# A change to a kernel

A Trainium2 kernel in raw Bass. Each change is traced through the code before it is run; then its result is given, and at the end why.

## The inputs

From the reference program:

~~~python
D_MODEL = 1024
BATCH = 1
SEQ = 256
DEPTH = 2
N_HEADS = 16
QK_NOPE_DIM = 64
QK_ROPE_DIM = 32
QK_DIM = QK_NOPE_DIM + QK_ROPE_DIM
V_HEAD_DIM = 64
Q_LORA_RANK = 384
KV_LORA_RANK = 256
ROPE_THETA = 10000.0
Q_BLOCK = 128
HYENA_WIDTH = 1024
HYENA_ORDER = 2
SHORT_CONV_WIDTH = 3
FILTER_EMB_DIM = 33
FILTER_HIDDEN = 64
DECAY_TARGET = 1e-2
FAST_DECAY_PCT = 0.3
SLOW_DECAY_PCT = 1.5
N_EXPERTS = 16
EC_CAPACITY_FACTOR = 2
EXPERT_FF = 1408
N_BRANCHES = 2
RMS_EPS = 1e-6
COL_Q = 0
COL_KV = COL_Q + Q_LORA_RANK
COL_KROPE = COL_KV + KV_LORA_RANK
COL_HYENA = COL_KROPE + QK_ROPE_DIM
COL_GATE = COL_HYENA + (HYENA_ORDER + 1) * HYENA_WIDTH
IN_COLS = COL_GATE + N_BRANCHES * D_MODEL
kernel_name = "hybrid_mla_hyena_ec_moe_encoder"
~~~

The reference program's inputs, by name, type and shape:

~~~text
x: float32 [1, 256, 1024]
norm1_w: float32 [2, 1024]
w_in: float32 [2, 1024, 5792]
q_a_norm_w: float32 [2, 384]
w_q_b: float32 [2, 384, 1536]
kv_a_norm_w: float32 [2, 256]
w_kv_b: float32 [2, 256, 2048]
q_norm_w: float32 [2, 96]
k_norm_w: float32 [2, 96]
short_conv_w: float32 [2, 3, 3072]
short_conv_b: float32 [2, 3072]
filt_w1: float32 [2, 33, 64]
filt_b1: float32 [2, 64]
filt_freq1: float32 [2, 64]
filt_w2: float32 [2, 64, 64]
filt_b2: float32 [2, 64]
filt_freq2: float32 [2, 64]
filt_w3: float32 [2, 64, 2048]
filt_skip: float32 [2, 2, 1024]
w_attn_branch: float32 [2, 1024, 1024]
w_hyena_branch: float32 [2, 1024, 1024]
w_out: float32 [2, 1024, 1024]
norm2_w: float32 [2, 1024]
router_w: float32 [2, 1024, 16]
expert_w_gate: float32 [2, 16, 1024, 1408]
expert_w_up: float32 [2, 16, 1024, 1408]
expert_w_down: float32 [2, 16, 1408, 1024]
~~~

## The kernel

This version passes the check below. Parts that the changes do not touch are left out, as marked.

~~~python
from contextlib import ExitStack
import concourse.bass as bass
from concourse import mybir
F32 = mybir.dt.float32
ALU = mybir.AluOpType
ACT = mybir.ActivationFunctionType
AX = mybir.AxisListType
ds = bass.ds
P = 128
D, S, DEPTH = 1024, 256, 2
SB, DB = S // P, D // P
NH, NOPE, ROPE, VD = 16, 64, 32, 64
QK = NOPE + ROPE
HALF = ROPE // 2
QR, KVR = 384, 256
LAT = QR + ROPE + KVR
QB, KVB = QR // P, KVR // P
E, FF = 16, 1408
CAP = 2 * S // E
GROUP = P // CAP
NG = E // GROUP
CT = P // CAP
FB = 3
FT = FB * P
NF_TILES = FF // P
TILES = [[FB * j + b for j in range(CT) if FB * j + b < NF_TILES] for b in range(FB)]
QW = [min(FT, FF - FT * j) for j in range(CT)]
ROWS_LAST = CAP * len(TILES[FB - 1])
NF = 384
HW = 512
EPS = 1e-6
FREE = 1
X_FREE = 3
UNIT = DB * 512
NU, RING, RING_UNITS = 17, 5, 14
SLOT_AT = (0, 4096, 9984, 14080, 18176)
SLOT = DB * FF
M1AT = 8192
M2AT = M1AT + DB * LAT
IA = 6
UP_TAIL = IA - (DB - IA)
A_COLS = IA * FF
GBU = 2 * SLOT - A_COLS
SPARE = NF_TILES * D + A_COLS - 12 * 1024 - DB * S - 3072 + 1280
def unit_slot(n):
    return (n + 4) % RING
def uT_block(b):
    return b // 4 % 3 * DB + b // 12 * 4 + b % 4
UNITS_IN_SLOT = [sum(unit_slot(n) == s for n in range(RING_UNITS)) for s in range(RING)]
C_ID = 0
C_COS = P
C_SIN = C_COS + SB * HALF
C_IOTA = C_SIN + SB * HALF
C_ONES = C_IOTA + P
C_EPS = C_ONES + 1
C_SUM = C_EPS + 1
C_F = C_SUM + E
C_IF = C_F + NF
C_FEAT = C_IF + 4 * P
C_N = C_FEAT + S
NK = NF // 4
KSC = QR + KVR
TWO_PI = 6.283185307179586
TWO_PI_PARTS = (6.28125, 0.0019350051879882812, 3.0199159795074593e-07)
ROUND = 12582912.0
PI_BELOW = 3.1415925
V_N1, V_QA, V_KVA = 0, DB, DB + QB
V_CW = V_KVA + KVB
V_CB = V_CW + 3 * 24
V_SKIP = V_CB + 24
V_FB1 = V_SKIP + 16
V_N = V_FB1 + 4
W_N2, W_RT = 0, DB
EP = 32
W_N = DB + DB * EP
def build(nc, x, vecs, fvecs, qkw_in, consts_in, decay_in, w_lat, w_q_b, units_in,
          filt12, filt3, w_ga, w_gbu, w_down, out):
    with ExitStack() as ctx:
        def sb(name, cols):
            return ctx.enter_context(nc.sbuf_tensor(name, [P, cols], F32))
        def sem(name):
            return ctx.enter_context(nc.semaphore(name))
        ring = sb("ring", 2 * SLOT)
        region = sb("region", 12 * 1024 + SPARE + DB * S + 3072)
        R = region[:, 0:12 * 1024]
        aT_t = region[:, 12 * 1024 + SPARE:12 * 1024 + SPARE + DB * S]
        W = region[:, 12 * 1024 + SPARE + DB * S:12 * 1024 + SPARE + DB * S + 3072]
        xt = sb("x", SB * D)
        xnT_t = sb("xnT", DB * S)
        uT_t = sb("uT", 24 * S)
# ... lines 91 to 95 left out
        ps_t = ctx.enter_context(nc.psum_tensor("ps", [P, 8, 512], F32))
        def bank(b, n=512, off=0, rows=P, row0=0):
            return ps_t[row0:row0 + rows, b, off:off + n]
# ... lines 99 to 102 left out
        uT = uT_t[:, :].rearrange("p (c s) -> p c s", s=S)
        aT = aT_t[:, :].rearrange("p (i s) -> p i s", s=S)
# ... lines 105 to 116 left out
        spec = R[:, 0:8192].rearrange("p (n b c) -> p n b c", n=2, b=4)
        z_t = R[:, 8192:10240].rearrange("p (h b c) -> p h b c", h=2, b=SB)
        ab = R[0:NK, 10240:12288].rearrange("p (k c) -> p k c", k=4)
# ... lines 120 to 126 left out
        terms = W[0:NK, 0:2048].rearrange("p (k c) -> p k c", k=4)
        yf = region[0:NK, 12 * 1024:12 * 1024 + 2048].rearrange("p (k c) -> p k c", k=4)
# ... lines 129 to 169 left out
        pos_flat = uT_t[:, 5440:5440 + SB * E]
        sg = [ring[:, M1AT + i * 512:M1AT + (i + 1) * 512] for i in range(3)]
        sg += [region[:, 12 * 1024 + 2048 + i * 512:12 * 1024 + 2560 + i * 512] for i in range(3)]
        sg += [W[:, 2048 + i * 512:2560 + i * 512] for i in range(2)]
        m1 = ring[:, M1AT:M2AT].rearrange("p (i c) -> p i c", i=DB)
        m2 = ring[:, M2AT:M2AT + QB * NH * QK].rearrange("p (i c) -> p i c", i=QB)
        def unit(n):
            if n >= RING_UNITS:
                return R[:, (n - RING_UNITS) * UNIT:(n - RING_UNITS + 1) * UNIT]
            a = SLOT_AT[unit_slot(n)]
            return ring[:, a:a + UNIT]
        def unit8(n):
            return unit(n).rearrange("p (i c) -> p i c", i=DB)
        wkv = unit(0).rearrange("p (i c) -> p i c", i=KVB)
        wg_a = (ring[:, GBU:2 * SLOT], region[:, NF_TILES * D:NF_TILES * D + A_COLS])
        wg_b = ring[:, 0:SLOT - A_COLS]
        wg = [[a[:, i * FF:(i + 1) * FF] for i in range(IA)] + [wg_b[:, i * FF:(i + 1) * FF] for i in range(DB - IA)]
              for a in wg_a]
        wgbu = ring[:, 0:GBU]
        wu = [ring[:, SLOT - A_COLS + i * FF:SLOT - A_COLS + (i + 1) * FF] for i in range(DB)]
        wd = R[:, 0:NF_TILES * D].rearrange("p (r d) -> p r d", r=NF_TILES)
        names = """one_dve consts_in dft_in vec_in fvec_in qkw_in filt_in decay_in wqb_in wgbu_in wu_tail_in out_done
        norm1_rms r_dve r2_dve xT_psum xw_dve xw_act r_psum xnT_dve lat_psum lat_rms lat_ready latT_psum latT_dve latT_act
        filt_psum arg_dve sin_act q_psum q_act kv_psum kv_dve ksq_act qkss_dve qkrms_act qw_pool kw_pool rqk_dve qkr_pool qkw_scaled qk_ready
        proj_psum conv_act conv_dve
        qkT_psum qkT_act score_psum max_dve exp_act p_dve pT_psum pT_dve pv_psum oT_act
        f3_psum h_dve habs_act habs_pool dft_psum hsum_psum hodd_act spec_dve
        zT_psum z_act zf_psum odd_act b_dve b_pool prod_dve yf_dve y_psum post_dve
        gate_psum branch_psum sig_act merged_dve
        wout_psum xmid_dve norm2_rms xn2_act xn2T_psum xn2T_dve xn2T_act lgT_psum lgT_dve lg_psum lmax_dve lexp_act
        aff_dve affT_psum pos_dve pos_psum
        pick_dve xs_psum xs_dve gsel_dve gselT_psum gselT_act gate_a gate_done up_done sil_act hid_dve hT_psum hT_dve
        o_psum o_act o_dve y2_psum x_dve""".split()
        s = {n: sem(n) for n in names}
        x_in = [sem(f"x_in{t}") for t in range(SB)]
        wlat_in = [sem(f"wlat_in{k}") for k in range(2)]
        wd_in = [sem(f"wd_in{b}") for b in range(3)]
        wga_in = [sem(f"wga_in{i}") for i in range(2)]
        unit_in = [sem(f"unit_in{i}") for i in range(RING)]
        late_in = [sem(f"late_in{i}") for i in range(NU - RING_UNITS)]
        block = ctx.enter_context(nc.Block())
        @block.sync
        def _(sp):
            for L in range(DEPTH):
                def unit_is_used(n):
                    if n == 0:
                        sp.wait_ge(s["kv_psum"], (L + 1) * 8)
                    elif n < 7:
                        sp.wait_ge(s["proj_psum"], L * 24 + 4 * n)
                    elif n < 11:
                        sp.wait_ge(s["gate_psum"], L * 8 + (4 if n < 9 else 8))
                    elif n < 15:
                        sp.wait_ge(s["branch_psum"], L * 8 + (4 if n < 13 else 8))
                    else:
                        sp.wait_ge(s["wout_psum"], L * 4 + 2 * (n - 14))
                if L == 0:
                    for t in range(SB):
                        sp.dma_start(x3[:, t], x[0, t * P:(t + 1) * P]).then_inc(x_in[t], 16)
                else:
                    sp.wait_ge(s["post_dve"], L * 4 + FREE)
                    sp.dma_start(vec[:, :], vecs[L]).then_inc(s["vec_in"], 16)
                sp.wait_ge(s["up_done"], L * E + FREE)
                for k in range(2):
                    cols = slice(DB * LAT // 2 * k, DB * LAT // 2 * (k + 1))
# ... lines 234 to 238 left out
                if L == 0:
                    sp.dma_start(cst[:, C_F:C_N], consts_in[:, C_F:C_N]).then_inc(s["dft_in"], 16)
                sp.wait_ge(s["xs_dve"], L * NG + FREE)
                sp.dma_start(fvec[:, :], fvecs[L]).then_inc(s["fvec_in"], 16)
                def load_gate_a(e):
                    sp.dma_start(wg_a[e % 2], w_ga[L * E + e]).then_inc(wga_in[e % 2], 16)
                def load_gate_b_up(e):
                    sp.dma_start(wgbu, w_gbu[L * E + e]).then_inc(s["wgbu_in"], 16)
                def load_gate_b_up_first(k):
                    cols = (slice(0, SLOT_AT[2]), slice(SLOT_AT[2], GBU))[k]
                    sp.dma_start(wgbu[:, cols], w_gbu[L * E, :, cols]).then_inc(s["wgbu_in"], 16)
                def load_gate_b_up_last(e):
                    for cols, arrived in ((slice(0, A_COLS), "wgbu_in"), (slice(A_COLS, 2 * SLOT - A_COLS), "wu_tail_in")):
                        sp.dma_start(wgbu[:, cols], w_gbu[L * E + e, :, cols]).then_inc(s[arrived], 16)
                def load_down(e):
                    sp.dma_start(R[:, 0:NF_TILES * D], w_down[L * E + e]).then_inc(wd_in[0], 16)
                def load_down_block(e, b, arrived):
                    cols = slice(CT * D * b, CT * D * b + len(TILES[b]) * D)
                    sp.dma_start(R[:, cols], w_down[L * E + e, :, cols]).then_inc(arrived, 16)
                for n in range(2, RING_UNITS):
                    if n == 3:
                        sp.wait_ge(s["q_psum"], (L + 1) * 6)
                    if n >= RING:
                        unit_is_used(n - RING)
                    sp.dma_start(unit(n), units_in[L, n]).then_inc(unit_in[unit_slot(n)], 16)
                for k, (reader, count) in enumerate((("prod_dve", 2), ("prod_dve", 4), ("yf_dve", 4))):
                    sp.wait_ge(s[reader], L * 4 + count)
                    sp.dma_start(unit(RING_UNITS + k), units_in[L, RING_UNITS + k]).then_inc(late_in[k], 16)
                unit_is_used(9)
                unit_is_used(10)
                load_gate_a(0)
                unit_is_used(11)
                unit_is_used(12)
                sp.wait_ge(s["merged_dve"], L * 8 + 3)
                load_gate_b_up_first(0)
                unit_is_used(13)
                load_gate_b_up_first(1)
                for b in range(FB):
# ... lines 277 to 281 left out
                for e in range(1, E):
                    if e < E - 1:
                        sp.wait_ge(s["gate_a"], L * E + e)
                        load_gate_a(e + 1)
                    sp.wait_ge(s["up_done"], L * E + e + FREE)
                    (load_gate_b_up if e < E - 1 else load_gate_b_up_last)(e)
                    sp.wait_ge(s["o_psum"], L * E + e + FREE)
                    if e < E - 1:
                        load_down(e)
                    else:
                        for b in range(FB):
                            load_down_block(e, b, wd_in[b])
# ... lines 294 to 297 left out
        def _(pool):
            for L in range(DEPTH):
                pool.wait_ge(s["qkw_scaled"], L + 1)
                for b in range(SB):
                    pool.wait_ge(s["q_act"], L * 6 + 3 * (b + 1))
                    nc.gpsimd.tensor_tensor(
                        q4[:, b], q4[:, b], qkw[:, 0:QK].unsqueeze(1).to_broadcast([P, NH, QK]),
                        ALU.mult).then_inc(s["qw_pool"], 1)
                for b in range(SB):
                    pool.wait_ge(s["ksq_act"], L * 2 + b + 1)
                    nc.gpsimd.tensor_tensor(
                        k4[:, b, :, 0:NOPE], k4[:, b, :, 0:NOPE],
                        qkw[:, QK:QK + NOPE].unsqueeze(1).to_broadcast([P, NH, NOPE]),
                        ALU.mult).then_inc(s["kw_pool"], 1)
                pool.drain()
                pool.wait_ge(s["rqk_dve"], L + 1)
                nc.gpsimd.tensor_tensor(
                    q4[:, 1], q4[:, 1], rqk[:, NH:2 * NH].unsqueeze(2).to_broadcast([P, NH, QK]),
                    ALU.mult).then_inc(s["qkr_pool"], 1)
                nc.gpsimd.tensor_tensor(
                    k4[:, 1, :, 0:NOPE], k4[:, 1, :, 0:NOPE],
                    rqk[:, 3 * NH:4 * NH].unsqueeze(2).to_broadcast([P, NH, NOPE]),
                    ALU.mult).then_inc(s["qkr_pool"], 1)
                for it in range(4):
                    pool.wait_ge(s["habs_act"], L * 4 + it + 1)
                    nc.gpsimd.tensor_tensor(habs[:, 0:HW], habs[:, 0:HW], habs[:, HW:2 * HW],
                                            ALU.add).then_inc(s["habs_pool"], 1)
                for it in range(4):
                    n, c = it // 2, it % 2
                    hb = [spec[0:NK, n, 2 + f, c * HW:(c + 1) * HW] for f in range(2)]
                    for f in range(2):
                        pool.wait_ge(s["b_dve"], L * 8 + 2 * it + f + 1)
                        nc.gpsimd.tensor_tensor(terms[:, 2 + f], ab[:, 2 + f], hb[f], ALU.mult)
                        m = nc.gpsimd.tensor_tensor(ab[:, 2 + f], ab[:, 2 + f], hb[1 - f], ALU.mult)
                    m.then_inc(s["b_pool"], 1)
        @block.tensor
        def _(pe):
            mm = nc.tensor.matmul
            tp = nc.tensor.transpose
            def unit_arrived(L, n):
                if n >= RING_UNITS:
                    pe.wait_ge(late_in[n - RING_UNITS], 16 * (L + 1))
                else:
                    pe.wait_ge(unit_in[unit_slot(n)], 16 * (L * UNITS_IN_SLOT[unit_slot(n)] + n // RING + 1))
            for n in ("gate_done", "up_done", "o_psum"):
                pe.sem_inc(s[n], FREE)
            for L in range(DEPTH):
                pe.wait_ge(s["consts_in"], 16)
                for k in range(4):
                    t, c = k // 2, k % 2
                    if L == 0:
                        pe.wait_ge(x_in[t], 16)
                    else:
                        pe.wait_ge(s["x_dve"], L * E * 4 + X_FREE - 3 + k)
                    for i in range(4 * c, 4 * c + 4):
# ... lines 353 to 355 left out
                def xw_arrived(i):
                    if i == 4:
                        pe.wait_ge(s["xw_dve"], L + 1)
                    else:
                        pe.wait_ge(s["xw_act"], 3 * L + (1, 2, None, 3)[i // 2])
                for t in range(SB):
# ... lines 362 to 379 left out
                def next_block():
                    b = next(blocks)
                    n, j = 1 + b // 4, b % 4
                    if j == 0:
                        unit_arrived(L, n)
                    if b >= 2:
                        pe.wait_ge(s["conv_dve"], L * 24 + b - 1)
                    half_block(b, 0)
                    def rest():
                        half_block(b, 1).then_inc(s["proj_psum"], 1)
                    return rest
                def half_block(b, k):
                    n, j = 1 + b // 4, b % 4
                    for i in range(4 * k, 4 * k + 4):
                        m = mm(bank(b % 2, S), unit8(n)[:, i, j * P:(j + 1) * P], xnT[:, i],
                               start=i == 0, stop=i == DB - 1)
                    return m
# ... lines 397 to 412 left out
                for g in range(6):
# ... lines 414 to 420 left out
                    if g == 1:
                        pe.wait_ge(s["consts_in"], 16)
                        pe.wait_ge(s["sin_act"], 2 * L + 1)
                        mm(bank(7, S), w12[:, 64:64 + P], h1T, start=True, stop=True).then_inc(s["filt_psum"], 1)
                unit_arrived(L, 0)
                for g in range(8):
# ... lines 427 to 436 left out
                gates = iter([(i, g) for i in range(DB) for g in range(2)])
                def next_gates():
                    i, g = next(gates)
                    if i % 4 == 0:
                        n = 7 + 2 * (i // 4) + g
                        unit_arrived(L, n)
                    if i >= 2 and g == 0:
                        pe.wait_ge(s["sig_act"], L * 8 + i)
                    gate_product(i, g, bank(7 if i else 2, S, g * S))
                def gate_product(i, g, dst):
                    for k in range(DB):
                        m = mm(dst, unit8(7 + 2 * (i // 4) + g)[:, k, i % 4 * P:(i % 4 + 1) * P], xnT[:, k],
                               start=k == 0, stop=k == DB - 1)
                    if g == 1:
                        m.then_inc(s["gate_psum"], 1)
# ... lines 452 to 496 left out
                pe.wait_ge(s["oT_act"], (L + 1) * (NH // 2))
                def filter_time(it):
                    n, c = it // 2, it % 2
                    if it == 0:
                        pe.wait_ge(s["sin_act"], 2 * L + 2)
                    else:
                        pe.wait_ge(s["h_dve"], L * 4 + it)
                    for t in range(SB):
                        k = slice(64 * t, 64 * (t + 1))
                        m = mm(bank(t), h2T[k], w3[k, n * D + c * HW:n * D + (c + 1) * HW], start=True, stop=True)
                    m.then_inc(s["f3_psum"], 1)
                def basis(par, f):
                    a = C_F + (2 * par + f) * NK
                    return cst[:, a:a + NK]
                def filter_spectrum(it):
                    pe.wait_ge(s["h_dve"], L * 4 + it + 1)
                    for f in range(2):
                        if it >= 1:
                            pe.wait_ge(s["spec_dve"], L * 12 + 3 * (it - 1) + f + 1)
                        for par in range(2):
                            m = mm(bank(3 + 2 * f + par, rows=NK), basis(par, f), hflt[:, it % 2, par], start=True, stop=True)
                        m.then_inc(s["dft_psum"], 1)
                def filter_sum(it):
                    pe.wait_ge(s["habs_pool"], L * 4 + it + 1)
                    if it == 0:
                        pe.wait_ge(s["sig_act"], L * 8 + 1)
                    else:
                        pe.wait_ge(s["spec_dve"], L * 12 + 3 * it)
                    for j in range(4):
                        m = mm(bank(2, 1, j), habs[:, j * P:(j + 1) * P], ones, start=True, stop=True)
                    m.then_inc(s["hsum_psum"], 1)
                def z_transposed(it):
                    n, c = it // 2, it % 2
                    if it == 0:
                        pe.wait_ge(s["h_dve"], (L + 1) * 4)
                    if it >= 1:
                        pe.wait_ge(s["z_act"], L * 4 + it)
                    if it >= 2:
                        pe.wait_ge(s["b_dve"], L * 8 + 2 * it)
                        pe.wait_ge(s["post_dve"], L * 4 + it - 1 + FREE)
                    for par in range(2):
                        for j in range(4):
                            m = tp(bank(par, P, j * P), uT[:, 4 * c + j, par::2], ident)
                    m.then_inc(s["zT_psum"], 1)
                def to_spectrum(it):
                    n, c = it // 2, it % 2
                    pe.wait_ge(s["z_act"], L * 4 + max(it + 1, 2))
                    if it == 0:
                        pe.wait_ge(s["spec_dve"], (L + 1) * 12)
                    else:
                        pe.wait_ge(s["b_dve"], L * 8 + 2 * it)
                    for f in range(2):
                        for par in range(2):
                            m = mm(bank(2 * f + par, rows=NK), basis(par, f), z_t[:, c, par], start=True, stop=True)
                        m.then_inc(s["zf_psum"], 1)
                def from_spectrum(it):
                    pe.wait_ge(s["yf_dve"], L * 4 + it + 1)
                    if it >= 1:
                        pe.wait_ge(s["post_dve"], L * 4 + it - 1 + FREE + 1)
                    for j in range(4):
                        for par in range(2):
                            for f in range(2):
                                a = C_IF + (2 * par + f) * P
                                m = mm(bank(5 + j // 2, P, (j % 2) * S + par * P), yf[:, 2 * par + f, j * P:(j + 1) * P],
                                       cst[0:NK, a:a + P], start=f == 0, stop=f == 1)
                        if j % 2:
                            m.then_inc(s["y_psum"], 1)
                def more_gates(count):
                    for _ in range(count):
                        next_gates()
                filter_time(0)
                for it in range(4):
                    if it < 3:
                        filter_time(it + 1)
                    filter_spectrum(it)
                    if it < 3:
                        more_gates(1)
                    else:
                        z_transposed(0)
                    filter_sum(it)
                z_transposed(1)
                more_gates(1)
                to_spectrum(0)
                more_gates(2)
                to_spectrum(1)
                from_spectrum(0)
                more_gates(3)
                z_transposed(2)
                from_spectrum(1)
                to_spectrum(2)
                more_gates(1)
                z_transposed(3)
                to_spectrum(3)
                more_gates(1)
                from_spectrum(2)
                more_gates(3)
                from_spectrum(3)
                for i in range(DB):
                    c, j = i // 4, i % 4
                    for g in range(2):
                        n = 11 + 2 * c + g
                        if j == 0:
                            unit_arrived(L, n)
                        if g == 0 and i >= 2:
                            pe.wait_ge(s["merged_dve"], L * 8 + i - 1)
                        if g == 1 and i == 0:
                            pe.wait_ge(s["post_dve"], (L + 1) * 4 + FREE)
                        for k in range(DB):
                            m = mm(bank(2 * (i % 2) + 1, S, g * S), unit8(n)[:, k, j * P:(j + 1) * P],
                                   (uT if g else aT)[:, k], start=k == 0, stop=k == DB - 1)
                    m.then_inc(s["branch_psum"], 1)
                def x_transposed(c):
                    for t in range(SB):
                        pe.wait_ge(s["xmid_dve"], L * 4 + 2 * c + t + 1)
                        for b in (2 * c, 2 * c + 1):
                            for i in (2 * b, 2 * b + 1):
                                m = tp(bank(b, P, i % 2 * S + t * P), x3[:, t, i * P:(i + 1) * P], ident)
                            if t == 1:
                                m.then_inc(s["xn2T_psum"], 1)
                pe.wait_ge(s["merged_dve"], L * 8 + 7)
                for c in range(2):
                    n = 15 + c
                    unit_arrived(L, n)
                    for t in range(SB):
                        if c and t:
                            x_transposed(0)
                        for k in range(DB):
                            if c == 0 and t == 0 and k == DB - 1:
                                pe.wait_ge(s["merged_dve"], (L + 1) * 8)
                            m = mm(bank(4 + 2 * c + t), mT[:, k, t * P:(t + 1) * P], unit8(n)[:, k],
                                   start=k == 0, stop=k == DB - 1)
                        m.then_inc(s["wout_psum"], 1)
# ... lines 629 to 651 left out
                def group(g, last):
                    pe.wait_ge(s["pick_dve"], L * NG + g + 1)
                    pe.wait_ge(s["xn2_act"], L + 1)
                    pe.wait_ge(s["o_act"], L * E + g * GROUP + FREE)
                    pe.wait_ge(s["o_dve"], L * E + g * GROUP + FREE)
                    for i in range(DB):
                        for t in range(SB):
                            m = mm(bank(i // 4, P, (i % 4) * P), xn2[:, t, i * P:(i + 1) * P], pick[:, t],
                                   start=t == 0, stop=t == SB - 1)
                        if i % 4 == 3:
                            m.then_inc(s["xs_psum"], 1)
                    pe.wait_ge(s["xs_dve"], L * NG + g + 1 + FREE)
                    for q in range(GROUP):
                        e = g * GROUP + q
                        n = L * E + e
                        def product(b, w, i):
                            for j in range(CT):
                                m = mm(bank(b, QW[j], rows=CAP, row0=CAP * j), xs[:, i, q * CAP:(q + 1) * CAP],
                                       w[i][:, j * FT:j * FT + QW[j]], start=i == 0, stop=i == DB - 1)
                            return m
                        pe.wait_ge(wga_in[q % 2], 8 * L * E + 32 * g + 16 * (q // 2) + 16)
                        pe.wait_ge(s["sil_act"], n + FREE)
                        for i in range(IA):
                            m = product(2, wg[q % 2], i)
# ... lines 676 to 679 left out
                        m.then_inc(s["gate_done"], 1)
                        pe.wait_ge(s["hid_dve"], n + FREE)
                        for i in range(DB):
                            if last and q == GROUP - 1 and i == UP_TAIL:
# ... lines 684 to 689 left out
                        m.then_inc(s["gselT_psum"], 1)
                        pe.wait_ge(s["hid_dve"], n + 1 + FREE)
                        for b in range(FB):
                            r = CAP * len(TILES[b])
                            m = tp(bank(5, r, b * P), hid_e[0:r, b * P:(b + 1) * P], ident[0:r, 0:r])
                        m.then_inc(s["hT_psum"], 1)
                        pe.wait_ge(s["hT_dve"], n + 1)
                        pe.wait_ge(s["o_act"], n + FREE)
                        pe.wait_ge(s["o_dve"], n + FREE)
                        for b in range(FB):
                            if b == 0:
# ... lines 701 to 711 left out
                        for k in range(4):
                            t, c = k // 2, k % 2
                            if k == 0:
                                pe.wait_ge(s["o_act"], n + 1 + FREE)
                            if k == 1:
                                pe.wait_ge(s["o_dve"], n + 1 + FREE)
                            pe.wait_ge(s["x_dve"], n * 4 + max(k - 1, 0) + X_FREE)
                            mm(bank(6 + k % 2), gselT[:, t * P:(t + 1) * P], o_sb[:, c * 512:(c + 1) * 512],
# ... lines 720 to 724 left out
        def _(act):
            af = nc.scalar.activation
            def conv(L, b):
                ch = uT_block(b)
                act.wait_ge(s["proj_psum"], L * 24 + b + 1)
                af(uT[:, ch], bank(b % 2, S), ACT.Identity, bias=vec[:, V_CB + ch:V_CB + ch + 1],
                   scale=vec[:, V_CW + 24 + ch:V_CW + 25 + ch]).then_inc(s["conv_act"], 1)
            def load_sqrt_table():
                af(small[:, 339:340], small[:, 338:339], ACT.Sqrt)
# ... lines 734 to 739 left out
            for L in range(DEPTH):
                load_sqrt_table()
                def squares_of_x(t):
                    if L == 0:
                        act.wait_ge(x_in[t], 16)
                    else:
                        act.wait_ge(s["x_dve"], L * E * 4 + X_FREE - 2 + 2 * t)
                    af(W[:, t * D:(t + 1) * D], x3[:, t], ACT.Square, accum_out=n1[:, t:t + 1])
# ... lines 748 to 798 left out
                for h in range(NH + 1):
# ... lines 800 to 809 left out
                    if h >= 1 and h % 2 == 0:
                        g = h - 1
                        act.wait_ge(s["pv_psum"], L * (NH // 2) + g // 2 + 1)
                        af(aT[:, g // 2], bank(7, S), ACT.Copy).then_inc(s["oT_act"], 1)
                def sigmoids(i, dst, b):
                    act.wait_ge(s["gate_psum"], L * 8 + i + 1)
                    af(dst, bank(b), ACT.Sigmoid).then_inc(s["sig_act"], 1)
                sigmoids(0, sg[0], 2)
                def abs_h(it):
                    act.wait_ge(s["h_dve"], L * 4 + it + 1)
                    if it >= 1:
                        act.wait_ge(s["hsum_psum"], L * 4 + it)
                    af(habs, W[:, 1024 * (it % 2):1024 * (it % 2 + 1)], ACT.Abs).then_inc(s["habs_act"], 1)
                def z_out(it):
                    act.wait_ge(s["zT_psum"], L * 4 + it + 1)
                    for par in range(2):
                        m = af(z_t[:, it % 2, par], bank(par), ACT.Copy)
                    m.then_inc(s["z_act"], 1)
                def odd_filter(it):
                    n, c = it // 2, it % 2
                    for f in range(2):
                        act.wait_ge(s["dft_psum"], L * 8 + 2 * it + f + 1)
                        af(spec[0:NK, n, 2 + f, c * HW:(c + 1) * HW], bank(4 + 2 * f, rows=NK),
                           ACT.Copy).then_inc(s["hodd_act"], 1)
                def odd_z(it):
                    if it >= 1:
                        act.wait_ge(s["prod_dve"], L * 4 + it)
                    for f in range(2):
                        act.wait_ge(s["zf_psum"], L * 8 + 2 * it + f + 1)
                        af(ab[:, 2 + f], bank(2 * f + 1, rows=NK), ACT.Copy).then_inc(s["odd_act"], 1)
                abs_h(0)
                odd_filter(0)
                abs_h(1)
                odd_filter(1)
                sigmoids(1, sg[1], 7)
                abs_h(2)
                odd_filter(2)
                abs_h(3)
                odd_filter(3)
                z_out(0)
                z_out(1)
                sigmoids(2, sg[2], 7)
                odd_z(0)
                sigmoids(3, sg[3], 7)
                odd_z(1)
                sigmoids(4, sg[4], 7)
                z_out(2)
                odd_z(2)
                sigmoids(5, sg[5], 7)
                z_out(3)
                odd_z(3)
                for i in range(6, DB):
                    sigmoids(i, sg[i], 7)
                def squares(c):
                    act.wait_ge(s["xmid_dve"], L * 4 + 2 * c + 2)
                    for t in range(SB):
                        af(W[:, t * HW:(t + 1) * HW], x3[:, t, c * HW:(c + 1) * HW], ACT.Square,
                           accum_out=(n2, n2b)[c][:, t:t + 1])
                    act.drain()
                def scaled_copies(b):
                    act.wait_ge(s["xn2T_psum"], L * 4 + b + 1)
                    for i in (2 * b, 2 * b + 1):
                        m = af(aT[:, i], bank(b, S, (i % 2) * S), ACT.Copy, scale=fvec[:, W_N2 + i:W_N2 + i + 1])
                    m.then_inc(s["xn2T_act"], 1)
                load_sqrt_table()
# ... lines 875 to 891 left out
                with act.Fori(0, E) as e:
                    n = L * E + e
                    act.wait_ge(s["gate_done"], n + 1 + FREE)
                    act.wait_ge(s["hid_dve"], n + FREE)
                    af(sil[:, 0:2 * P], bank(2, 2 * P), ACT.Silu)
                    af(sil[0:ROWS_LAST, 2 * P:FT], bank(2, P, 2 * P, rows=ROWS_LAST),
                       ACT.Silu).then_inc(s["sil_act"], 1)
                    act.wait_ge(s["gselT_psum"], n + 1)
                    af(gselT, bank(4, S), ACT.Copy).then_inc(s["gselT_act"], 1)
                    act.wait_ge(s["o_psum"], n + 1 + FREE)
                    af(o_sb[:, 0:512], bank(0), ACT.Copy).then_inc(s["o_act"], 1)
        @block.vector
        def _(dve):
            tt, ts, stt = nc.vector.tensor_tensor, nc.vector.tensor_scalar, nc.vector.scalar_tensor_tensor
            recip, copy, reduce = nc.vector.reciprocal, nc.vector.tensor_copy, nc.vector.tensor_reduce
            def conv(L, b):
                ch = uT_block(b)
                dve.wait_ge(s["conv_act"], L * 24 + b + 1)
                pb = b % 2
                stt(uT[:, ch, 1:S], bank(pb, S - 1), vec[:, V_CW + ch:V_CW + ch + 1], uT[:, ch, 1:S],
                    ALU.mult, ALU.add)
                dve.drain()
                stt(uT[:, ch, 0:S - 1], bank(pb, S - 1, 1), vec[:, V_CW + 48 + ch:V_CW + 49 + ch],
                    uT[:, ch, 0:S - 1], ALU.mult, ALU.add).then_inc(s["conv_dve"], 1)
            def sine_argument(L, k):
                dve.wait_ge(s["filt_psum"], 2 * L + k + 1)
# ... lines 918 to 931 left out
            def rope(T, A, B, cos, sin, swap=None):
                tt(A, T, cos, ALU.mult)
                tt(B[:, :, 0], T[:, :, 1], sin, ALU.mult)
                tt(B[:, :, 1], T[:, :, 0], sin, ALU.mult)
                dve.drain()
                tt(T[:, :, 0], A[:, :, 0], B[:, :, 0], ALU.subtract)
                tt(T[:, :, 1], A[:, :, 1], B[:, :, 1], ALU.add)
# ... lines 939 to 942 left out
            for L in range(DEPTH):
# ... lines 944 to 993 left out
                for g in range(8):
# ... lines 995 to 1002 left out
                    if 1 <= g < 5:
                        dve.wait_ge(s["q_act"], L * 6 + (3 if g < 3 else 6))
                        r = 8 * (g - 1)
                        reduce(ssqk[:, r:r + 8], qsq_rows[:, r:r + 8], AX.X, ALU.add)
# ... lines 1007 to 1062 left out
                def decayed(it):
                    if it == 0:
                        dve.wait_ge(s["decay_in"], 16 * (L + 1))
                    if it >= 2:
                        dve.wait_ge(s["dft_psum"], L * 8 + 2 * (it - 1))
                        dve.wait_ge(s["habs_act"], L * 4 + it - 1)
                    dve.wait_ge(s["f3_psum"], L * 4 + it + 1)
                    c = it % 2
                    for t in range(SB):
                        m = tt(hflt[:, it % 2, t], bank(t), decay[:, t, c * HW:(c + 1) * HW], ALU.mult)
                    m.then_inc(s["h_dve"], 1)
                decayed(0)
                for it in range(4):
                    n, c = it // 2, it % 2
                    cs = slice(c * HW, (c + 1) * HW)
                    if it < 3:
                        decayed(it + 1)
                    for f in range(2):
                        dve.wait_ge(s["hodd_act"], L * 8 + 2 * it + f + 1)
                        even, odd = bank(3 + 2 * f, rows=NK), spec[0:NK, n, 2 + f, cs]
                        tt(spec[0:NK, n, f, cs], even, odd, ALU.add)
                        tt(odd, even, odd, ALU.subtract).then_inc(s["spec_dve"], 1)
                    dve.wait_ge(s["hsum_psum"], L * 4 + it + 1)
                    k = n * DB + 4 * c
                    copy(hsum[:, k:k + 4], bank(2, 4)).then_inc(s["spec_dve"], 1)
                    dve.drain()
                    recip(hinv[:, k:k + 4], hsum[:, k:k + 4])
                    tt(hskip[:, k:k + 4], hsum[:, k:k + 4], vec[:, V_SKIP + k:V_SKIP + k + 4], ALU.mult)
                    dve.drain()
                def products(it):
                    n, c = it // 2, it % 2
                    ha = [spec[0:NK, n, f, c * HW:(c + 1) * HW] for f in range(2)]
                    dve.drain()
                    for f in range(2):
                        dve.wait_ge(s["odd_act"], L * 8 + 2 * it + f + 1)
                        even, odd = bank(2 * f, rows=NK), ab[:, 2 + f]
                        tt(ab[:, f], even, odd, ALU.add)
                        tt(odd, even, odd, ALU.subtract).then_inc(s["b_dve"], 1)
                    dve.drain()
                    for f in range(2):
                        tt(terms[:, f], ab[:, f], ha[f], ALU.mult)
                        tt(ab[:, f], ab[:, f], ha[1 - f], ALU.mult)
                    dve.drain()
                    tt(terms[:, 0], terms[:, 0], terms[:, 1], ALU.subtract)
                    tt(ab[:, 0], ab[:, 0], ab[:, 1], ALU.add)
                    dve.wait_ge(s["b_pool"], L * 4 + it + 1)
                    tt(terms[:, 2], terms[:, 2], terms[:, 3], ALU.subtract)
                    dve.drain()
                    tt(terms[:, 1], ab[:, 2], ab[:, 3], ALU.add).then_inc(s["prod_dve"], 1)
                def spectrum(it):
                    dve.drain()
                    if it >= 1:
                        dve.wait_ge(s["y_psum"], L * 8 + 2 * it)
                    for par, op in enumerate((ALU.add, ALU.subtract)):
                        tt(yf[:, 2 * par], terms[:, 0], terms[:, 2], op)
                        m = tt(yf[:, 2 * par + 1], ab[:, 0], terms[:, 1], op)
                    m.then_inc(s["yf_dve"], 1)
                def gate_z(it):
                    n, c = it // 2, it % 2
                    for jj in range(2):
                        dve.wait_ge(s["y_psum"], L * 8 + 2 * it + jj + 1)
                        b0 = 4 * c + 2 * jj
                        for r in range(2):
                            k = n * DB + b0 + r
                            in_time = uT[:, b0 + r].rearrange("p (m two) -> p m two", two=2)
                            stt(in_time, in_time, hskip[:, k:k + 1],
                                bank(5 + jj, S, r * S).rearrange("p (two m) -> p m two", two=2), ALU.mult, ALU.add)
                        dve.drain()
                        for r in range(2):
                            k = n * DB + b0 + r
                            m = stt(uT[:, b0 + r], uT[:, b0 + r], hinv[:, k:k + 1], uT[:, 8 * (n + 1) + b0 + r],
                                    ALU.mult, ALU.mult)
                    m.then_inc(s["post_dve"], 1)
                products(0)
                spectrum(0)
                products(1)
                gate_z(0)
                spectrum(1)
                gate_z(1)
                products(2)
                spectrum(2)
                products(3)
                gate_z(2)
                spectrum(3)
                gate_z(3)
                for i in range(DB):
                    dve.wait_ge(s["sig_act"], L * 8 + i + 1)
                    dve.wait_ge(s["branch_psum"], L * 8 + i + 1)
                    gm = gm_t[:, i % 2]
                    tt(gm, sg[i], bank(2 * (i % 2) + 1), ALU.mult)
                    dve.drain()
                    tt(mT[:, i], gm[:, 0:S], gm[:, S:2 * S], ALU.add).then_inc(s["merged_dve"], 1)
                for k in range(4):
                    c, t = k // 2, k % 2
                    dve.wait_ge(s["wout_psum"], L * 4 + k + 1)
                    xc = x3[:, t, c * 512:(c + 1) * 512]
                    tt(xc, xc, bank(4 + k), ALU.add).then_inc(s["xmid_dve"], 1)
                dve.wait_ge(s["fvec_in"], 16 * (L + 1))
                for b in (0, 2):
                    dve.wait_ge(s["xn2T_psum"], L * 4 + b + 1)
                    for i in (2 * b, 2 * b + 1):
                        m = ts(aT[:, i], bank(b, S, (i % 2) * S), fvec[:, W_N2 + i:W_N2 + i + 1], None, ALU.mult)
                    m.then_inc(s["xn2T_dve"], 1)
                dve.wait_ge(s["norm2_rms"], L + 1)
# ... lines 1167 to 1196 left out
                with dve.Fori(0, NG) as g:
# ... lines 1198 to 1209 left out
                    for q in range(GROUP):
# ... lines 1211 to 1215 left out
                        m.then_inc(s["gsel_dve"], 1)
                        dve.wait_ge(s["sil_act"], n + 1 + FREE)
                        dve.wait_ge(s["up_done"], n + 1 + FREE)
                        tt(hid_e[:, 0:2 * P], sil[:, 0:2 * P], bank(3, 2 * P), ALU.mult)
                        tt(hid_e[0:ROWS_LAST, 2 * P:FT], sil[0:ROWS_LAST, 2 * P:FT],
                           bank(3, P, 2 * P, rows=ROWS_LAST), ALU.mult).then_inc(s["hid_dve"], 1)
                        dve.wait_ge(s["hT_psum"], n + 1)
                        copy(hT[:, 0:2 * P + ROWS_LAST], bank(5, 2 * P + ROWS_LAST)).then_inc(s["hT_dve"], 1)
                        dve.wait_ge(s["o_psum"], n + 1 + FREE)
                        copy(o_sb[:, 512:1024], bank(1)).then_inc(s["o_dve"], 1)
                        for k in range(4):
                            t, c = k // 2, k % 2
                            dve.wait_ge(s["y2_psum"], n * 4 + k + 1)
                            xc = x3[:, t, c * 512:(c + 1) * 512]
                            tt(xc, xc, bank(6 + k % 2), ALU.add).then_inc(s["x_dve"], 1)
def constants():
    import numpy as np
# ... lines 1233 to 1240 left out
    for par in range(2):
# ... lines 1242 to 1266 left out
def kernel(**inputs):
# ... lines 1268 to 1271 left out
    def cols(v):
        return v.reshape(DEPTH, -1, P).transpose(0, 2, 1)
    def k_major(w):
        return w.reshape(DEPTH, -1, P, w.shape[-1]).transpose(0, 2, 1, 3)
    def k_major_experts(w, tiles):
        w = w.reshape(DEPTH * E, -1, P, w.shape[-1])[:, tiles]
        return w.transpose(0, 2, 1, 3).reshape(DEPTH * E, P, -1)
# ... lines 1279 to 1293 left out
    def half(w, c0):
        return w[..., c0:c0 + HW].reshape(DEPTH, P, UNIT)
# ... lines 1296 to 1317 left out
    for name, v in feed.items():
        v = np.ascontiguousarray(v)
        arrays[name + "_dram"] = v
        args.append(nc.dram_tensor(name + "_dram", v.shape, mybir.dt.from_np(v.dtype), kind="ExternalInput").ap())
    args.append(nc.dram_tensor("out_dram", (1, S, D), F32, kind="ExternalOutput").ap())
# ... lines 1323 to 1326 left out
~~~

## The check

Each version is built for the chip and then run in the instruction-level simulator with its race detector on. The run must end, and the outputs must be finite and agree with the reference within bounds. A version can fail by a data race, a semaphore race, a deadlock, NaN or inf, wrong values, a read of memory that it has not written, or a refusal by the build. The simulator fills memory that was never written with NaN and refuses most reads of bytes that still belong to an earlier tile. The race detector takes semaphore waits and drains, with what follows from them, as order. Queue order serves between TensorE's matmuls and transposes, except in the row-tile case below; on another engine it does not order a compute instruction's write after an earlier compute instruction's read, whatever the distance. It also counts as data races, when nothing orders them, two engines on one PSUM bank and 32-partition quadrant, reads included; two matmuls from different row tiles of one tiling mode into one bank and quadrant; and two Pool instructions in which different Q7 cores both read or both write the same 16 partitions, the cores being counted from each operand's start partition. A wait on an engine's compute instruction covers its earlier compute instructions. Most reads of SBUF or PSUM bytes last written under another tensor's name are refused, padding included.

## Change 1, to the kernel above

~~~diff
--- before.py
+++ after.py
@@ -194,7 +194,7 @@
         proj_psum conv_act conv_dve
         qkT_psum qkT_act score_psum max_dve exp_act p_dve pT_psum pT_dve pv_psum oT_act
         f3_psum h_dve habs_act habs_pool dft_psum hsum_psum hodd_act spec_dve
-        zT_psum z_act zf_psum odd_act b_dve b_pool prod_dve yf_dve y_psum post_dve
+        zT_psum z_act zf_psum odd_act b_dve prod_dve yf_dve y_psum post_dve
         gate_psum branch_psum sig_act merged_dve
         wout_psum xmid_dve norm2_rms xn2_act xn2T_psum xn2T_dve xn2T_act lgT_psum lgT_dve lg_psum lmax_dve lexp_act
         aff_dve affT_psum pos_dve pos_psum
@@ -261,7 +261,7 @@
                     if n >= RING:
                         unit_is_used(n - RING)
                     sp.dma_start(unit(n), units_in[L, n]).then_inc(unit_in[unit_slot(n)], 16)
-                for k, (reader, count) in enumerate((("prod_dve", 2), ("prod_dve", 4), ("yf_dve", 4))):
+                for k, (reader, count) in enumerate((("prod_dve", 2), ("prod_dve", 4), ("prod_dve", 4))):
                     sp.wait_ge(s[reader], L * 4 + count)
                     sp.dma_start(unit(RING_UNITS + k), units_in[L, RING_UNITS + k]).then_inc(late_in[k], 16)
                 unit_is_used(9)
@@ -322,14 +322,6 @@
                     pool.wait_ge(s["habs_act"], L * 4 + it + 1)
                     nc.gpsimd.tensor_tensor(habs[:, 0:HW], habs[:, 0:HW], habs[:, HW:2 * HW],
                                             ALU.add).then_inc(s["habs_pool"], 1)
-                for it in range(4):
-                    n, c = it // 2, it % 2
-                    hb = [spec[0:NK, n, 2 + f, c * HW:(c + 1) * HW] for f in range(2)]
-                    for f in range(2):
-                        pool.wait_ge(s["b_dve"], L * 8 + 2 * it + f + 1)
-                        nc.gpsimd.tensor_tensor(terms[:, 2 + f], ab[:, 2 + f], hb[f], ALU.mult)
-                        m = nc.gpsimd.tensor_tensor(ab[:, 2 + f], ab[:, 2 + f], hb[1 - f], ALU.mult)
-                    m.then_inc(s["b_pool"], 1)
         @block.tensor
         def _(pe):
             mm = nc.tensor.matmul
@@ -561,50 +553,67 @@
                                        cst[0:NK, a:a + P], start=f == 0, stop=f == 1)
                         if j % 2:
                             m.then_inc(s["y_psum"], 1)
-                def more_gates(count):
-                    for _ in range(count):
-                        next_gates()
+                def branch(i, g):
+                    c, j = i // 4, i % 4
+                    n = 11 + 2 * c + g
+                    if j == 0:
+                        unit_arrived(L, n)
+                    if i < 2 and g == 0:
+                        pe.wait_ge(s["b_dve"], (L + 1) * 8)
+                    elif i < 2:
+                        pe.wait_ge(s["post_dve"], (L + 1) * 4 + FREE)
+                    elif g == 0:
+                        pe.wait_ge(s["merged_dve"], L * 8 + i - 1)
+                    for k in range(DB):
+                        m = mm(bank(2 * (i % 2) + 1, S, g * S), unit8(n)[:, k, j * P:(j + 1) * P],
+                               (uT if g else aT)[:, k], start=k == 0, stop=k == DB - 1)
+                    if g == 1:
+                        m.then_inc(s["branch_psum"], 1)
                 filter_time(0)
-                for it in range(4):
-                    if it < 3:
-                        filter_time(it + 1)
-                    filter_spectrum(it)
-                    if it < 3:
-                        more_gates(1)
-                    else:
-                        z_transposed(0)
-                    filter_sum(it)
+                next_gates()
+                filter_time(1)
+                filter_spectrum(0)
+                filter_sum(0)
+                filter_time(2)
+                filter_spectrum(1)
+                filter_sum(1)
+                filter_time(3)
+                filter_spectrum(2)
+                filter_sum(2)
+                z_transposed(0)
+                filter_spectrum(3)
                 z_transposed(1)
-                more_gates(1)
+                filter_sum(3)
+                next_gates()
                 to_spectrum(0)
-                more_gates(2)
+                next_gates()
+                next_gates()
                 to_spectrum(1)
+                next_gates()
                 from_spectrum(0)
-                more_gates(3)
+                next_gates()
                 z_transposed(2)
+                next_gates()
+                to_spectrum(2)
+                next_gates()
                 from_spectrum(1)
-                to_spectrum(2)
-                more_gates(1)
+                next_gates()
                 z_transposed(3)
+                next_gates()
                 to_spectrum(3)
-                more_gates(1)
+                next_gates()
                 from_spectrum(2)
-                more_gates(3)
+                next_gates()
+                branch(0, 0)
+                next_gates()
+                next_gates()
                 from_spectrum(3)
-                for i in range(DB):
-                    c, j = i // 4, i % 4
-                    for g in range(2):
-                        n = 11 + 2 * c + g
-                        if j == 0:
-                            unit_arrived(L, n)
-                        if g == 0 and i >= 2:
-                            pe.wait_ge(s["merged_dve"], L * 8 + i - 1)
-                        if g == 1 and i == 0:
-                            pe.wait_ge(s["post_dve"], (L + 1) * 4 + FREE)
-                        for k in range(DB):
-                            m = mm(bank(2 * (i % 2) + 1, S, g * S), unit8(n)[:, k, j * P:(j + 1) * P],
-                                   (uT if g else aT)[:, k], start=k == 0, stop=k == DB - 1)
-                    m.then_inc(s["branch_psum"], 1)
+                branch(1, 0)
+                branch(0, 1)
+                branch(1, 1)
+                for i in range(2, DB):
+                    branch(i, 0)
+                    branch(i, 1)
                 def x_transposed(c):
                     for t in range(SB):
                         pe.wait_ge(s["xmid_dve"], L * 4 + 2 * c + t + 1)
@@ -841,22 +850,22 @@
                 odd_filter(0)
                 abs_h(1)
                 odd_filter(1)
-                sigmoids(1, sg[1], 7)
                 abs_h(2)
                 odd_filter(2)
                 abs_h(3)
+                z_out(0)
                 odd_filter(3)
-                z_out(0)
                 z_out(1)
+                sigmoids(1, sg[1], 7)
+                odd_z(0)
                 sigmoids(2, sg[2], 7)
-                odd_z(0)
+                odd_z(1)
                 sigmoids(3, sg[3], 7)
-                odd_z(1)
-                sigmoids(4, sg[4], 7)
                 z_out(2)
                 odd_z(2)
+                sigmoids(4, sg[4], 7)
+                z_out(3)
                 sigmoids(5, sg[5], 7)
-                z_out(3)
                 odd_z(3)
                 for i in range(6, DB):
                     sigmoids(i, sg[i], 7)
@@ -1089,33 +1098,32 @@
                     recip(hinv[:, k:k + 4], hsum[:, k:k + 4])
                     tt(hskip[:, k:k + 4], hsum[:, k:k + 4], vec[:, V_SKIP + k:V_SKIP + k + 4], ALU.mult)
                     dve.drain()
-                def products(it):
-                    n, c = it // 2, it % 2
-                    ha = [spec[0:NK, n, f, c * HW:(c + 1) * HW] for f in range(2)]
+                def sums(it):
                     dve.drain()
                     for f in range(2):
                         dve.wait_ge(s["odd_act"], L * 8 + 2 * it + f + 1)
                         even, odd = bank(2 * f, rows=NK), ab[:, 2 + f]
                         tt(ab[:, f], even, odd, ALU.add)
                         tt(odd, even, odd, ALU.subtract).then_inc(s["b_dve"], 1)
+                def products(it):
+                    n, c = it // 2, it % 2
+                    filt = spec[0:NK, n, :, c * HW:(c + 1) * HW]
+                    by_part = [t.rearrange("p (k f) c -> p f k c", f=2) for t in (filt, ab, terms)]
+                    filt_f, ab_f, terms_f = [[t[:, f] for f in range(2)] for t in by_part]
                     dve.drain()
+                    tt(terms[:, :], ab[:, :], filt, ALU.mult)
                     for f in range(2):
-                        tt(terms[:, f], ab[:, f], ha[f], ALU.mult)
-                        tt(ab[:, f], ab[:, f], ha[1 - f], ALU.mult)
+                        tt(ab_f[f], ab_f[f], filt_f[1 - f], ALU.mult)
                     dve.drain()
-                    tt(terms[:, 0], terms[:, 0], terms[:, 1], ALU.subtract)
-                    tt(ab[:, 0], ab[:, 0], ab[:, 1], ALU.add)
-                    dve.wait_ge(s["b_pool"], L * 4 + it + 1)
-                    tt(terms[:, 2], terms[:, 2], terms[:, 3], ALU.subtract)
+                    tt(terms_f[0], terms_f[0], terms_f[1], ALU.subtract)
                     dve.drain()
-                    tt(terms[:, 1], ab[:, 2], ab[:, 3], ALU.add).then_inc(s["prod_dve"], 1)
+                    tt(terms_f[1], ab_f[0], ab_f[1], ALU.add).then_inc(s["prod_dve"], 1)
                 def spectrum(it):
                     dve.drain()
                     if it >= 1:
                         dve.wait_ge(s["y_psum"], L * 8 + 2 * it)
                     for par, op in enumerate((ALU.add, ALU.subtract)):
-                        tt(yf[:, 2 * par], terms[:, 0], terms[:, 2], op)
-                        m = tt(yf[:, 2 * par + 1], ab[:, 0], terms[:, 1], op)
+                        m = tt(yf[:, 2 * par:2 * par + 2], terms[:, 0:2], terms[:, 2:4], op)
                     m.then_inc(s["yf_dve"], 1)
                 def gate_z(it):
                     n, c = it // 2, it % 2
@@ -1133,14 +1141,18 @@
                             m = stt(uT[:, b0 + r], uT[:, b0 + r], hinv[:, k:k + 1], uT[:, 8 * (n + 1) + b0 + r],
                                     ALU.mult, ALU.mult)
                     m.then_inc(s["post_dve"], 1)
+                sums(0)
                 products(0)
                 spectrum(0)
+                sums(1)
+                gate_z(0)
                 products(1)
-                gate_z(0)
                 spectrum(1)
+                sums(2)
                 gate_z(1)
                 products(2)
                 spectrum(2)
+                sums(3)
                 products(3)
                 gate_z(2)
                 spectrum(3)
~~~

### Trace

1. Inventory, in diff order.
- `names`: `b_pool` dropped.
- SP: the third late unit (16, `R[8192:12288]`) waits `prod_dve` 4 instead of `yf_dve` 4.
- Pool: the `terms`/`ab` products are removed.
- PE: `more_gates` is replaced by single `next_gates()` calls in a new order. `branch(i, g)` becomes a function, with (0,0) issued before `from_spectrum(3)`. Banks 0-7.
- ACT: `sigmoids`, `z_out` and `odd_z` are reordered.
- DVE: `products` is split into `sums` and `products`, with merged operands over `ab`, `terms`, `spec` and a new layout of results. `spectrum` reads only `terms`. The call order changes.

2. `b_pool`. Its increment was in the removed Pool loop and its wait `dve.wait_ge(s["b_pool"], L * 4 + it + 1)` is removed as well. No printed line uses the name any more.

3. Arithmetic of `products`. `"p (k f) c -> p f k c"` with f=2 makes `ab_f[f]` the indices f and 2+f. `sums` puts the sums in 0,1 and the differences in 2,3; `spec` has the same layout. `terms` = `ab*filt`; `ab_f[f] *= filt_f[1-f]`; `terms_f[0] -= terms_f[1]` leaves the real parts in 0,2; `terms_f[1] = ab_f[0] + ab_f[1]` leaves the imaginary parts in 1,3. `yf[:, 2*par:2*par+2]` = `terms[0:2]` op `terms[2:4]`, real and imaginary as before. Shapes are [96,4,512] and [96,2,512], all in SBUF and starting at partition 0, so both DVE inputs share a quadrant.

4. Does DVE overwrite anything still being read? `tt(ab_f[f], ab_f[f], ...)` follows the read of `ab` with no drain, but each such write is in place: its instruction reads those bytes itself. The element streams run in one order, and the Trainium skill's VectorE page says a write after an unfenced read is not the stale case; the stale case is read after write. The check's rule is stricter, so the pattern was tested against the unchanged `tt(odd, even, odd, ALU.subtract)`, which has the same form and stands in the version that passes. The other conflicts have drains: before `terms_f[0]` is written, before `terms_f[1]` is written, at the head of `spectrum`, of `sums` (after the last read of `ab`) and of `products` (after `spectrum` read `terms`).

5. ACT against DVE on `ab`. `odd_z(it)` waits `prod_dve` L*4+it, whose increment sits on the last `ab` read of `products(it-1)`. `sums(it)` then waits `odd_act`. Closed for it = 1, 2 and 3.

6. Is unit 16 loaded too early? It covers `z_t` (8192:10240) and `ab` (10240:12288). `spectrum` no longer reads `ab`, so `prod_dve` 4 follows the last `ab` read. `z_t` is last read by `to_spectrum(3)`, whose `zf_psum` leads to `odd_act`, `sums(3)`, `products(3)`. Unit 14 (spec n=0) at 2 and unit 15 (spec n=1) at 4 have only DVE readers left.

7. `terms` shares `W[0:2048]` with `hflt`. `products(0)` now writes all four parts at once. It follows `odd_act`, hence `abs_h(3)` on ACT and `filter_spectrum(3)` on PE. The reader ends first.

8. Gate calls. New calls total 14, as before (3+1+2+3+1+1+3). They are c1=(1,0), c2=(1,1), c3=(2,0) ... c14=(7,1). Bank 7 at c1: `oT_act` for all eight copies was awaited before the first `filter_time`; (1,1) needs no wait, the sigmoid coming after it.

9. Filter phase run by hand, L=0. `filter_time(3)` waits `h_dve` 3. `z_transposed(0)` waits `h_dve` 4, needing `decayed(3)`, which needs `f3_psum` 4, `dft_psum` 4 and `habs_act` 2, all issued earlier. Banks 0,1 are thereby free. ACT: `abs_h(3)` needs `hsum_psum` 3 (issued before `z_transposed(0)`), then `z_out(0)`, then `odd_filter(3)` needs `dft_psum` 8. `filter_spectrum(3)` needs `spec_dve` 8. `z_transposed(1)` needs `z_act` 1, already possible. `filter_sum(3)` needs `habs_pool` 4 and `spec_dve` 9. No circle.

10. Spectrum phase. `to_spectrum(0)` needs `z_act` 2 and `spec_dve` 12: banks 0-3 are free. c3 waits `sig_act` 2: ACT's `sigmoids(1)` needs `gate_psum` 2 from c2, earlier on PE. `to_spectrum(1)` needs `b_dve` 2 from `sums(0)`, after `odd_z(0)`. c5 waits `sig_act` 3, fed by c4. `from_spectrum(0)` needs `yf_dve` 1. `z_transposed(2)` needs `b_dve` 4 and post of `gate_z(0)`: DVE's `sums(1)` needs `odd_z(1)`, which needs `prod_dve` 1 and `zf_psum` 4; `gate_z(0)` needs `y_psum` 2. All are earlier.

11. Middle and end. c7 needs `sigmoids(3)`, fed by c6. `to_spectrum(2)` needs `z_act` 3. c9 needs `sigmoids(4)`, after `odd_z(2)`, fed by c8. `from_spectrum(1)` needs `yf_dve` 2; `z_transposed(3)` needs `b_dve` 6 and `gate_z(1)`, after it. c11 needs `sigmoids(5)`, after `z_out(3)`, fed by c10. `from_spectrum(2)` needs `yf_dve` 3 and `gate_z(1)`. c13 needs `sigmoids(6)`, after `odd_z(3)`, fed by c12. `from_spectrum(3)` needs `yf_dve` 4 and `gate_z(2)`, both after `from_spectrum(2)`. Every wait points backwards.

12. Early `branch(0, 0)` in bank 1. It waits `b_dve` 8, and `sums(3)` follows ACT's reads of banks 1,3 through `odd_act`, so both readers of banks 0-3 are past. `branch(1, 0)` in bank 3 has the same wait. Does `branch(0, 1)`'s start clear a group? The Trainium skill's PSUM page says the bits of the whole bank are cleared but not the data; (0,0) was already complete, so its 256 columns survive. Nothing else writes bank 1 between. `aT` is complete since the `oT_act` wait; `uT` for g=1 waits `post_dve` for `gate_z(3)`. From i=2, `merged_dve` i-1 frees the bank, and `branch_psum` still counts once per i.

13. Unit arrivals. c7 and c8 use units 9,10, loaded after projection units 4,5. `branch(0,0)` uses unit 11, loaded after unit 6; unit 12 waits `gate_psum` 4, met at c6. SP is never waiting on something PE reaches only afterwards.

14. `sg` moves: `sg[6]` and `sg[7]` at `W[2048:3072]` lie beyond `terms`, and `sigmoids(6)` follows `filter_sum(3)` through `gate_psum`. `yf` ends where `sg[3]` begins.

15. Forecast: no fault found. The riskiest new access is `branch(0, 0)` writing bank 1 while the spectra are still in progress; `pe.wait_ge(s["b_dve"], (L + 1) * 8)` closes it. What remains open is only the unprinted aliases in `R` and `W`.

Verdict before the run: it passes the check (chance of passing: 91 in 100).

### Result

The version failed with a data race.

~~~text
RaceCondition: Single-core race (core 0)
WRITE(region) without proper synchronization with prior op READ(region) which is DVE instruction #245, but this WRITE is only synchronized with DVE instructions through #244.
Prior Instruction I-5945 : DVE TensorTensor out=[dt.float32@region_set+17920:[[20992, 96], [1, 2048]]] in=[dt.float32@region_set+10240:[[20992, 96], [1, 2048]], dt.float32@region_set:[[20992, 96], [1024, 4], [1, 512]]] op=AluOpType.mult 
Current Instruction I-5946 : DVE TensorTensor out=[dt.float32@region_set+10240:[[20992, 96], [1024, 2], [1, 512]]] in=[dt.float32@region_set+10240:[[20992, 96], [1024, 2], [1, 512]], dt.float32@region_set+1024:[[20992, 96], [2048, 2], [1, 512]]] op=AluOpType.mult 
~~~

## Trying a fix

The message names two neighbours in `products`. Prior I-5945, DVE #245, is `tt(terms[:, :], ab[:, :], filt, ALU.mult)`: its input at +10240 is all 2048 columns of `ab`. Current I-5946 is the first `tt(ab_f[f], ab_f[f], filt_f[1 - f], ALU.mult)`: it writes 512 columns at +10240 and 512 at +11264, parts 0 and 2. The head drain orders only through #244. Queue order does not order a DVE write after an earlier read. Step 4 dismissed this by analogy with `tt(odd, even, odd, ALU.subtract)`, whose preceding read of `odd` has exactly the written range; here the merged read is wider. The `f = 1` write meets the same read. A repair needs a drain between the product and the loop: one covers both writes and keeps the merged product. The other rewrites of `terms` and `ab` have drains already.

~~~diff
--- before.py
+++ after.py
@@ -1113,4 +1113,5 @@
                     dve.drain()
                     tt(terms[:, :], ab[:, :], filt, ALU.mult)
+                    dve.drain()
                     for f in range(2):
                         tt(ab_f[f], ab_f[f], filt_f[1 - f], ALU.mult)
~~~

The added drain completes the read of all of `ab` before either in-place write. The two loop writes touch parts 0, 2 and 1, 3, so they need no drain between them, and the next drain covers their results. No semaphore count or wait changes, so no new deadlock arises. The remaining risk is a second fault hidden behind this one, in the new order on PE and ACT or in unprinted aliases; the recount of the waits found none. Chance of passing: 90 in 100.

The patched version passed the check.

The pass confirms that one drain orders both loop writes after the merged read; the patched version was not run on a chip. It cures the fault and keeps the merged product. One claim of the try is false: "The other rewrites of `terms` and `ab` have drains already." In `sums`, `tt(odd, even, odd, ALU.subtract)` rewrites part of `ab` with no drain after the add that reads it; the check passes that pair.

## Why change 1 failed

The check's own rule decides: on an engine other than TensorE, queue order does not order a write after an earlier read. Before the change each product read exactly the part that the next instruction read and rewrote; likely that in-place read replaced the earlier read's record, which is inferred. Harm on a chip is unclear: the stale case that the Trainium skill's VectorE page measures is an unfenced read after write.

The trace in hindsight. Step 4 went wrong. It found the place and set it aside: "each such write is in place: its instruction reads those bytes itself". An instruction's own read does not order the separate, earlier read by the merged product.

It then credited the VectorE page with more than its warning, which concerns a read after a write; that is no clearance for the reverse. Nor does "The element streams run in one order" help: the merged product walks parts 0 to 3 of `ab`, while the f=0 write walks parts 0 and 2.

Last, it knew that "The check's rule is stricter" and still closed on `tt(odd, even, odd, ALU.subtract)` standing in the passing code. Comparing `ab[:, :]` with `ab_f[f]`, and looking for a drain between them, would have shown that this pair is not "the same form". With step 4 closed, step 15 found no fault and ranked `branch(0, 0)` as riskiest.

Recounted, the 14 gate calls, the unit waits and the semaphore chains of steps 8 to 13 hold, and the patched version passed with all of them in place.

To carry over. When several DVE products are merged into one wider read followed by in-place writes of parts of that operand, look for a drain, or a semaphore wait that covers the read, between the read and each write; neither the write's own read of those bytes nor a similar unfenced pair with identical operands orders it for the check.
